# A change to a kernel

A Trainium2 kernel in raw Bass. Each change is traced through the code before it is run; then its result is given, and at the end why.

## The inputs

From the reference program:

~~~python
D_MODEL = 1024
BATCH = 1
SEQ = 256
DEPTH = 2
CTX_LEN = 256
GRID_W = 64
N_MIXERS = 2
FFN_DIM = 2816
N_FOURIER_GROUPS = 4
FOURIER_GROUP_DIM = D_MODEL // N_FOURIER_GROUPS
RET_HEADS = 4
RET_QK_DIM = D_MODEL // RET_HEADS
RET_V_DIM = 2 * D_MODEL // RET_HEADS
RET_QK_TOTAL = RET_HEADS * RET_QK_DIM
RET_V_TOTAL = RET_HEADS * RET_V_DIM
RET_IN_DIM = 2 * RET_QK_TOTAL + 2 * RET_V_TOTAL
RET_CHUNK = 128
ROPE_BASE = 10000.0
N_MOD = 9
NORM_EPS = 1e-6
N_FOURIER_LAYERS = (DEPTH + N_MIXERS - 1) // N_MIXERS
N_RET_LAYERS = DEPTH // N_MIXERS
D_FF = 2816
HG_DK = 128
HG_HEADS = D_MODEL // HG_DK
HG_DV = D_MODEL // HG_HEADS
HG_WK = HG_HEADS * HG_DK
HG_WV = HG_HEADS * HG_DV
HG_CHUNK = 64
ATT_PATTERNS = ((128, 1), (512, 4), (2048, 16))
ATT_GROUPS = 3
ATT_HEADS = 4
ATT_DH = 128
ATT_W = ATT_GROUPS * ATT_HEADS * ATT_DH
ATT_OUT = ATT_HEADS * ATT_DH
ROPE_THETA = 10000.0
EPS = 1e-6
P_IN = sum(SPLIT_SIZES)
_drawn_inputs = setup_inputs
def setup_inputs(seed=0):
    out = dict(first_inputs(seed))
    for name, value in second_inputs(seed + 1).items():
        if name != "x":
            out[name + "_2"] = value
    return out
def setup_inputs(seed=0):
    import zlib
    import numpy as np
    out = dict(_drawn_inputs(seed))
    spreads = {}
    factors = {'ada_b': 2.926,
     'norm_g': 4.055,
     'four_b': 8.0,
     'hgrn_lb_logits_2': 3.436,
     'attn_q_norm_2': 8.0,
     'attn_k_norm_2': 8.0}
    for name, (base, spread) in spreads.items():
        noise = np.random.default_rng([zlib.crc32(name.encode()), seed]).standard_normal(out[name].shape)
        drawn = base * np.exp(spread * noise) if base else spread * noise
        out[name] = __import__('jax').numpy.asarray(drawn.astype(out[name].dtype))
    for name, factor in factors.items():
        out[name] = (out[name] * factor).astype(out[name].dtype)
    return out
~~~

## The kernel

This version passes the check below. Parts that the changes do not touch are left out, as marked.

~~~python
from contextlib import ExitStack
import numpy as np
import concourse.bass as bass
from concourse import mybir
F32 = mybir.dt.float32
F32R = mybir.dt.float32r
I32 = mybir.dt.int32
ALU = mybir.AluOpType
ACT = mybir.ActivationFunctionType
AXX = mybir.AxisListType.X
ds = bass.ds
P = 128
D = 1024
DC = D // P
SEQ = 256
# ... lines 16 to 19 left out
SLOTS = 4
# ... lines 21 to 23 left out
HH = 8
AG, AH = 3, 4
# ... lines 26 to 28 left out
LEVELS = (1, 2, 4, 8, 16, 32, 64)
def constants():
# ... lines 31 to 51 left out
    lv = [s == t] + [(s // (2 * b) == t // (2 * b)) & (s % (2 * b) < b) & (t % (2 * b) >= b) for b in LEVELS]
    hmask = np.stack(lv, 1).astype(np.int32)
    f = lambda a: np.ascontiguousarray(a, dtype=np.float32)
    return dict(dft=f(dft), rope1=f(rope1), rope2=f(rope2), dist=f(dist), amask=f(amask),
                hmask=np.ascontiguousarray(hmask), ident=f(np.eye(P)))
def build(nc, A, out, stop=None):
    const = {k: nc.inline_tensor(v, name=f"const_{k}") for k, v in constants().items()}
    const = {k: (v.ap() if hasattr(v, "ap") and callable(v.ap) else v) for k, v in const.items()}
    phases, order = {}, []
    def phase(name, units, ks, blocks):
        assert units % SLOTS == 0
        first = sum(p["rounds"] for p in phases.values())
        phases[name] = dict(name=name, first=first, rounds=units // SLOTS, ks=ks, blocks=blocks)
        order.append(name)
    def columns(w, k0, ks, c0, per_round=SLOTS):
        v = w.rearrange("(k p) n -> p k n", p=P)
# ... lines 68 to 74 stand in the diff
    def ffn_phases(tag, gate, up, down):
        c0 = 0
        for half, n in enumerate(HALVES):
# ... lines 78 to 86 left out
    for l in range(DEPTH):
        for j in range(2):
            if j:
                if l == 0:
                    phase("four", DC, DC, columns(A["four_w"][0], 0, DC, 0))
                else:
# ... lines 93 to 98 left out
                    lo, hi = columns(A["ret_w_out"][0], 0, 8, 0, 2), columns(A["ret_w_out"][0], 8, 8, 0, 2)
                    phase("ret_out", 2 * DC, 8, lambda it, s, lo=lo, hi=hi: (hi if s % 2 else lo)(it, s // 2))
            ffn_phases(f"a{l}{j}", A["ffn_w_gate"][l, j], A["ffn_w_up"][l, j], A["ffn_w_down"][l, j])
    for l in range(DEPTH):
# ... lines 103 to 112 stand in the diff
        phase(f"wout{l}", 8, DC, columns(A["w_out_2"][l], 0, DC, 0))
        ffn_phases(f"b{l}1", w2[:, 0:FFN], w2[:, FFN:2 * FFN], A["ffn2_w_out_2"][l])
    steps = []
    count = dict(norm=0, ffn=0, t=0, hi=0, lo=0, sq=0, ss=0, src="x_in")
    def norm(T, gain, mod, mode):
# ... lines 118 to 133 left out
    def ffn(tag, T, mod, nrm):
        steps.append(("ffn", dict(tag=tag, f=count["ffn"], T=T, mod=mod, norm=nrm)))
# ... lines 136 to 175 stand in the diff
    for l in range(DEPTH):
# ... lines 177 to 199 left out
    with ExitStack() as ctx:
# ... lines 201 to 204 left out
        KMAX = max(HALVES)
        raw = [sb(f"raw{s}", [P, KMAX, P]) for s in range(SLOTS)]
        ident = sb("ident", [P, P])
        ones = sb("ones", [P, P])
        vec = sb("vec", [P, 3 * P])
# ... lines 210 to 212 left out
        eps = sb("eps", [P, 1])
        silu_g = [sb(f"silu_g{p}", [P, 512]) for p in range(2)]
        square = sb("square", [P, 512])
        sumsq = sb("sumsq", [P, 512])
        rstd = sb("rstd", [P, 4])
        lb = sb("lb", [P, 2, HH])
        lb1 = sb("lb1", [P, 2, HH])
# ... lines 220 to 226 left out
        ssum = sb("ssum", [P, 2])
# ... lines 228 to 233 left out
        whi = [whi_all[:, s, :, :] for s in range(SLOTS)]
        wlo = [wlo_all[:, s, :, :] for s in range(SLOTS)]
        base += 2 * 1024 * block_kib
        room = nc.sbuf_usable_end - base
        def at(name, shape, kib, dt=F32):
            size = 4 * int(np.prod(shape[1:]))
            assert kib * 1024 + size <= room, (name, kib, size, room)
            return nc.alloc_sbuf_tensor_at(name, shape, dt, offset=base + int(kib * 1024))
# ... lines 242 to 273 left out
        h2_hi = at("h2_hi", [P, KMAX, SEQ], 24, F32R)
# ... lines 275 to 306 stand in the diff
            return raw[2 * t + half][:, DC:KMAX, :]
        onehot = mod[:].rearrange("p l j k s -> p (l j k s)")[:, 0:2 * P - 1]
        bank = [ctx.enter_context(nc.psum_tensor(f"bank{i}", [P, 512], F32)) for i in range(8)]
        landed = [sem(f"landed{s}") for s in range(SLOTS)]
        hi_done = [sem(f"hi_done{s}") for s in range(SLOTS)]
        lo_done = [sem(f"lo_done{s}") for s in range(SLOTS)]
        mm_done = [sem(f"mm_done{s}") for s in range(SLOTS)]
        bank_free = [sem(f"bank_free{s}") for s in range(SLOTS)]
# ... lines 315 to 336 left out
        stat = sem("stat")
# ... lines 338 to 346 left out
        f_a, f_ae, f_aed, f_b, f_hi, f_lo = [sem(f"four_{n}") for n in ("a", "a_sb", "a_sb_dve", "b", "hi", "lo")]
# ... lines 348 to 356 stand in the diff
        out_t = sem("out_t")
# ... lines 358 to 363 left out
        next_ks = {n: (phases[order[i + 1]]["ks"] if i + 1 < len(order) else None) for i, n in enumerate(order)}
# ... lines 365 to 382 left out
            def after(self, n=None):
                self.eng.wait_ge(self.s, self.n if n is None else n)
        def rounds(eng, name, body, unroll=False):
# ... lines 386 to 409 left out
            sp.dma_start(ident[:], const["ident"]).then_inc(in_sem, 16)
# ... lines 411 to 463 left out
        def _(pe):
# ... lines 465 to 521 left out
            def pair(hi, lo, T):
                return lambda s, k: (hi[:, k, 0:T], lo[:, k, 0:T])
# ... lines 524 to 670 left out
            def do_mixer(a):
                l = a["l"]
                moving, ready = normed(a["norm"])
                attended = pair(ob_hi, ob_lo, SEQ)
# ... lines 675 to 681 stand in the diff
                                    if k0 == 0:
                                        slot_ready(s, p["first"])
# ... lines 684 to 697 left out
                def row_sum(row, last, b, sq, s_):
                    pe.matmul(bank[b][:, 0:SEQ], onehot[:, P - 1 - row:2 * P - 1 - row], sq, start=(row == 0),
                              stop=(row == last)).then_inc(s_, 1)
                def row_spread(row, b, e, rr):
                    return pe.matmul(bank[b][:, e * SEQ:(e + 1) * SEQ], ident[:, row:row + 1].to_broadcast([P, P]), rr,
                                     start=True, stop=True)
                def sum_(c):
                    if c == 0:
                        pe.wait_ge(onehot_ready, 1)
# ... lines 707 to 734 stand in the diff
                        q, kk = a_qk[:, 4 * g + hh, :], a_qk[:, 12 + 4 * g + hh, :]
                        mm = pe.matmul(bank[4][:, g * P:(g + 1) * P], q[:, 0:P], kk[:, 0:P], start=True, stop=True)
                    mm.then_inc(att["s"], 1)
                    for g in range(AG):
                        q, kk = a_qk[:, 4 * g + hh, :], a_qk[:, 12 + 4 * g + hh, :]
# ... lines 740 to 743 left out
                def turn_probs(hh):
                    n = AH * l + hh
                    pe.wait_ge(att["p"], 2 * (n + 1))
                    flat = []
                    for g in range(AG):
                        flat += [a_s[:, g * P:(g + 1) * P], a_s[:, 384 + g * SEQ:384 + g * SEQ + P]]
                    flat += [a_s[:, 384 + g * SEQ + P:384 + (g + 1) * SEQ] for g in range(AG)]
                    for i, src in enumerate(flat):
                        mm = pe.transpose(bank[4 + i // 4][:, (i % 4) * P:(i % 4 + 1) * P], src, ident[:])
                        if i in (3, 7, 8):
                            mm.then_inc(att["pt"], 1)
# ... lines 755 to 760 stand in the diff
                        pe.matmul(bank[7][:, 0:SEQ], a_v[0][:, g, hh, :], a_pt[:, g * SEQ:(g + 1) * SEQ],
                                  start=(g == 0), stop=False)
                    for g in range(AG):
# ... lines 764 to 780 stand in the diff
                    pe.wait_ge(hg["d"], 9 * (l + 1))
                    pe.wait_ge(hg["cp"], 32 * (l + 1))
                    for h in range(HH):
                        mm = pe.matmul(bank[4 + h // 4][:, (h % 4) * P:(h % 4 + 1) * P], g_d[:, h, 0:P], g_d[:, h, P:SEQ],
# ... lines 785 to 815 stand in the diff
            for kind, a in steps:
                do[kind](a)
# ... lines 818 to 827 left out
        def _(act):
# ... lines 829 to 890 left out
            def do_ffn(a):
                T = a["T"]
# ... lines 893 to 909 left out
            def do_retention(a):
                for h in range(RH):
# ... lines 912 to 923 left out
                    def values(it, s, r):
                        if h and s == 0:
                            act.wait_ge(rt["yt"], 2 * h)
                            act.wait_ge(rt["zlo"], h)
                        act.copy(r_vf[:, s, :], bank[s][:]).then_inc(rt["vf"], 1)
                        act.wait_ge(rt["vf"], 4 * h + s + 1)
                        act.nop().then_inc(bank_free[s], 1)
                    stream(f"ret_v{h}", values)
                    def gate(it, s, r):
                        if h and s == 0:
                            act.wait_ge(rt["z"], 2 * h)
                        act.activation(r_g[:, s, :], bank[s][:, 0:SEQ], ACT.Silu).then_inc(bank_free[s], 1)
                    stream(f"ret_g{h}", gate)
                    act.wait_ge(rt["var"], h + 1)
                    act.activation(rroot[:], mv[:, :, 1], ACT.Sqrt, bias=eps[:]).then_inc(rt["root"], 1)
                stream("ret_out")
            def do_mixer(a):
                l = a["l"]
                def take(dst, func):
                    def evacuate(s, k, r):
                        act.activation(dst[:, k, :], bank[s][:, 0:SEQ], func).then_inc(bank_free[s], 1)
                    return evacuate
# ... lines 946 to 952 stand in the diff
                        n = 5 * l + n0 + c // SLOTS
                        if s == 0 and n:
                            act.wait_ge(att["vt"], 2 * n)
                        act.copy(vfm[:, s, :], bank[s][:, 0:SEQ]).then_inc(att["vf"], 1)
# ... lines 957 to 964 stand in the diff
                    act.wait_ge(mm_done[s], r + 1)
                    if ph in takes:
                        takes[ph](s, SLOTS * it + s, r)
# ... lines 968 to 974 stand in the diff
                    for t in range(2):
# ... lines 976 to 1003 stand in the diff
                p = phases[f"br_a{l}"]
                for it in range(p["rounds"]):
                    r = p["first"] + it
                    for s in range(SLOTS):
# ... lines 1008 to 1010 left out
                        act.wait_ge(hg["mf"], DC * l + k + 1)
                        act.copy(m_hi[:, k, :], m_f[k % 2][:]).then_inc(hg["mhi"], 1)
# ... lines 1013 to 1018 left out
        def _(dve):
            link = Link(dve, links["dve"])
            tt, stt, tsc = dve.tensor_tensor, dve.scalar_tensor_tensor, dve.tensor_scalar
            def split_lo(s, r, ks):
                if ks is None:
                    return
                dve.wait_ge(hi_done[s], r + 1)
                tt(wlo[s][:, 0:ks, :], raw[s][:, 0:ks, :], whi[s][:, 0:ks, :].bitcast(F32),
                   ALU.subtract).then_inc(lo_done[s], 1)
# ... lines 1028 to 1160 left out
            def do_ffn(a):
                T = a["T"]
# ... lines 1163 to 1196 left out
            def do_retention(a):
# ... lines 1198 to 1259 left out
                def add(it, s, r):
# ... lines 1261 to 1264 left out
            def do_mixer(a):
                l = a["l"]
                dve.wait_ge(tab_sem, 48)
                def after_act(ph, it, s):
                    dve.wait_ge(bank_free[s], phases[f"{ph}{l}"]["first"] + it + 2)
                def unit(ph, it, s):
                    p = phases[f"{ph}{l}"]
                    r, k = p["first"] + it, SLOTS * it + s
# ... lines 1273 to 1293 stand in the diff
                    gain = (V_QN if i < 6 else V_KN) + AG * l + g
                    for c in (2 * i, 2 * i + 1):
                        after_act("att_qk", c // SLOTS, c % SLOTS)
                    dve.wait_ge(att["sp"], n + 1)
                    stt(two, two, vec[:, gain:gain + 1], bank[6][:].rearrange("p (c t) -> p c t", c=2), ALU.mult,
                        ALU.mult).then_inc(att["tk"], 1)
                    dve.wait_ge(att["tk"], n + 1)
                    if i:
                        dve.wait_ge(att["rope"], n)
# ... lines 1303 to 1311 left out
                def maxima(hh):
                    n = AH * l + hh
                    if n:
                        dve.wait_ge(att["pt"], 3 * n)
                    if hh == 0:
                        dve.wait_ge(att["rope"], 12 * (l + 1))
# ... lines 1318 to 1321 left out
                    dve.tensor_reduce(smax[:, 0, 0:1], a_s[:, 0:384], AXX, ALU.max)
                    link(dve.tensor_reduce(smax[:, 0, 1:2], a_s[:, 384:1152], AXX, ALU.max))
# ... lines 1324 to 1349 stand in the diff
                    dve.nop().then_inc(hg["d"], 1)
                def halves(tile_, b):
                    v = tile_[:].rearrange("p h t -> p (h t)").rearrange("p (n s b) -> p n s b", s=2, b=b)
                    return v[:, :, 0, :], v[:, :, 1, :]
                def decay(lv):
                    if lv == 0:
                        return
# ... lines 1357 to 1413 stand in the diff
                p = phases[f"br_a{l}"]
                for it in range(p["rounds"]):
                    r = p["first"] + it
                    for s in range(SLOTS):
# ... lines 1418 to 1427 stand in the diff
                stream(f"wout{l}", lambda it, s, r: residual(x2, s, SLOTS * it + s, SEQ, lambda k, st: 1.0), True)
            do = dict(first=do_first, norm=do_norm, ffn=do_ffn, fourier=do_fourier,
# ... lines 1430 to 1432 left out
            for i in range(4):
                dve.wait_ge(out_t, i + 1)
                t, half = i // 2, i % 2
                dve.tensor_copy(tok_out[:, t, half * 512:(half + 1) * 512], bank[4 + i][:]).then_inc(out_ready, 1)
        @block.gpsimd
        def _(pool):
# ... lines 1439 to 1462 left out
            def do_ffn(a):
                T = a["T"]
# ... lines 1465 to 1481 left out
            def do_retention(a):
                for h in range(RH):
# ... lines 1484 to 1487 left out
                    tt(z_lo[:, c, :], r_z[:], z_hi[:, c, :].bitcast(F32), ALU.subtract).then_inc(rt["zlo"], 1)
            def do_mixer(a):
                l = a["l"]
                if l == 0:
# ... lines 1492 to 1510 stand in the diff
                    do[kind](a)
# ... lines 1512 to 1515 left out
def program(nc, shapes, stop=None):
    A = {n: nc.dram_tensor(f"in_{n}", shapes[n], F32, kind="ExternalInput").ap() for n in _INS}
# ... lines 1518 to 1527 left out
~~~

## The check

Each version is built for the chip and then run in the instruction-level simulator with its race detector on. The run must end, and the outputs must be finite and agree with the reference within bounds. A version can fail by a data race, a semaphore race, a deadlock, NaN or inf, wrong values, a read of memory that it has not written, or a refusal by the build. The simulator fills memory that was never written with NaN and refuses most reads of bytes that still belong to an earlier tile.

## Change 1, to the kernel above

~~~diff
--- before.py
+++ after.py
@@ -68,7 +68,7 @@
         return lambda it, s: v[:, k0:k0 + ks, ds((per_round * it + (c0 + s)) * P, P)]
     ADA_ROWS = {"a00": [(0, j) for j in range(2, 8)], "a01": [(0, 8)] + [(1, j) for j in range(5)],
                 "a10": [(1, j) for j in range(5, NMOD)]}
-    ROW_SLOT = (2, 12, 21, 31, 40, 50)
+    ROW_SLOT = (3, 13, 22, 31, 41, 50)
     ada_units, row_number = [], {}
     def ada_source(l, j, k):
         return A["ada_w"][l][k * P:(k + 1) * P, j * D:(j + 1) * D]
@@ -103,10 +103,8 @@
         w1, w2 = A["ffn1_w_in_2"][l], A["ffn2_w_in_2"][l]
         ffn_phases(f"b{l}0", w1[:, 0:FFN], w1[:, FFN:2 * FFN], A["ffn1_w_out_2"][l])
         w = A["w_in_2"][l]
-        phase(f"att_qk{l}", 24, DC, columns(w, 0, DC, 32))
-        phase(f"att_v{l}", 12, DC, columns(w, 0, DC, 56))
-        for n, i in (("hi", 2), ("hq", 0), ("hf", 1), ("hg", 3)):
-            phase(f"{n}{l}", 8, DC, columns(w, 0, DC, 8 * i))
+        for n, units, c0 in (("hq", 8, 0), ("hf", 8, 8), ("att_qk", 24, 32), ("hi", 8, 16), ("att_v", 12, 56), ("hg", 8, 24)):
+            phase(f"{n}{l}", units, DC, columns(w, 0, DC, c0))
         phase(f"gates{l}", 16, DC, columns(w, 0, DC, 68))
         phase(f"br_b{l}", 8, AH, columns(A["w_branch_b_2"][l], 0, AH, 0))
         phase(f"br_a{l}", 8, DC, columns(A["w_branch_a_2"][l], 0, DC, 0))
@@ -136,40 +134,48 @@
         count["ffn"] += 1
         count["src"] = tag + "dn1"
     def mixer_order():
-        units = [(ph, it, s) for ph, n in (("att_qk", 6), ("att_v", 3), ("hi", 2), ("hq", 2), ("hf", 2), ("hg", 2),
+        units = [(ph, it, s) for ph, n in (("hq", 2), ("hf", 2), ("att_qk", 6), ("hi", 2), ("att_v", 3), ("hg", 2),
                                            ("gates", 4), ("br_b", 2)) for it in range(n) for s in range(SLOTS)]
         side = [[] for _ in units]
+        QK, HI, HG = 16, 40, 60
         def put(u, *item):
-            side[min(u, len(units) - 1)].append(item)
+            side[u].append(item)
+        put(QK, "keys", 0)
+        for lv in range(8):
+            u = QK + 4 * lv
+            put(u, "decay", lv)
+            put(u + 1, "totals", lv)
+            for half in range(2):
+                put(u + 2 + half, "pairs", lv, half)
+                put(u + 2 + half, "keep", lv, half)
+        put(QK + 32, "decay", 8)
+        put(QK + 34, "cross", 0)
+        for half in range(2):
+            put(QK + 35 + half, "values", half)
+            put(QK + 35 + half, "squares", half)
         for c in range(24):
-            put(max(c + 2, 4), "sum", c)
+            put(QK + c + 2, "sum", c)
             if c % 12 == 11:
-                put(c + 3, "root", c // 12)
-        for i in range(12):
-            put((15 + 2 * i) if i < 6 else (16 + 2 * i), "spread", i)
-            put((16 + 2 * i) if i < 6 else (17 + 2 * i), "rope", i)
+                put(QK + c + 2, "root", c // 12)
+        for i, u in enumerate((33, 37, 41, 45, 48, 50, 51, 53, 54, 56, 57, 59)):
+            put(u - 1, "spread", i)
+            put(u, "rope", i)
         for n in range(5):
-            put(29 + 4 * n, "turn", n)
+            put(HI + 4 * n + 4, "turn", n)
+        put(HG, "hsum", 0)
+        put(HG, "hroot", 0)
+        for j in range(4):
+            put(HG + 2 + j, "hspread", j)
+            put(HG + 9 + 2 * j, "hgate", j)
+            put(HG + 10 + 2 * j, "hout", j)
         for hh in range(AH):
-            u = 46 + 5 * hh
-            for d, kind in enumerate(("scores", "maxima", "probs", "turn_probs", "attend", "attended")):
+            u = HG + 2 + 5 * hh
+            for d, kind in ((0, "scores"), (0, "maxima"), (1, "probs"), (2, "scale"), (3, "turn_probs"), (4, "attend"),
+                            (4, "attended")):
                 put(u + d, kind, hh)
-        put(67, "keys", 0)
-        for lv in range(9):
-            u = 67 + 2 * lv
-            put(u, "decay", lv)
-            if lv < 8:
-                put(u + 1, "pairs", lv)
-                put(u + 2, "keep", lv)
-        put(84, "cross", 0)
-        put(85, "cross_out", 0)
-        put(86, "values", 0)
-        for kind in ("squares", "hsum", "hroot", "hspread", "hout"):
-            put(99, kind, 0)
         for (ph, it, s), items in zip(units, side):
             yield "unit", ph, it, s
             yield from items
-    POOL_LO = ("gates",)
     V_AB0, V_NG, V_C = 0, 72, 120
     V_AB1, V_CC, V_FIN, V_FB, V_N1, V_NM = 128, 200, 208, 216, 224, 240
     V_N2, V_LB, V_ON, V_QN, V_KN = 256, 272, 288, 304, 310
@@ -275,32 +281,33 @@
         h2_lo = at("h2_lo", [P, KMAX, SEQ], 36, F32R)
         t2_full = at("t2_full", [P, DC, SEQ], 24)
         sq_fin = at("sq_fin", [P, DC, SEQ], 32)
-        ob_hi = at("ob_hi", [P, AH, SEQ], 24, F32R)
-        ob_lo = at("ob_lo", [P, AH, SEQ], 28, F32R)
-        vfm = at("vfm", [P, 4, SEQ], 32)
-        a_qk = at("a_qk", [P, 24, SEQ], 36)
-        g_q = at("g_q", [P, HH, SEQ], 60)
-        g_pr = at("g_pr", [P, HH, SEQ], 68)
-        g_g = at("g_g", [P, HH, SEQ], 76)
-        a_s = at("a_s", [P, 1152], 84)
-        a_pt = at("a_pt", [P, 1152], 89)
-        a_sq = [at(f"a_sq{s}", [P, SEQ], 94 + s) for s in range(SLOTS)]
-        a_rr = [at(f"a_rr{u}", [P, SEQ], 98 + u) for u in range(2)]
+        g_q = at("g_q", [P, HH, SEQ], 24)
+        g_pr = at("g_pr", [P, HH, SEQ], 32)
+        g_k = at("g_k", [P, HH, SEQ], 40)
+        g_ps = at("g_ps", [P, HH, SEQ], 48)
+        g_d = at("g_d", [P, HH, SEQ], 56)
+        g_a = [at(f"g_a{j}", [P, 2, 3, P], 64 + 3 * j) for j in range(4)]
+        a_qk = at("a_qk", [P, 24, SEQ], 76)
+        vfm = at("vfm", [P, 4, SEQ], 100)
+        a_s = at("a_s", [P, 1152], 104)
+        g_rr = at("g_rr", [P, SEQ], 109)
         amask = at("amask", [P, 1152], 110)
         rope2 = at("rope2", [P, 2, SEQ], 115)
         hmask = at("hmask", [P, 8, P], 117, I32)
-        g_k = at("g_k", [P, HH, SEQ], 36)
-        g_ps = at("g_ps", [P, HH, SEQ], 44)
-        g_d = at("g_d", [P, HH, SEQ], 52)
-        g_a = [at(f"g_a{j}", [P, 2, 3, P], (84, 87, 90, 32)[j]) for j in range(4)]
-        g_rr = at("g_rr", [P, SEQ], 93)
-        gates = at("gates", [P, 16, SEQ], 94)
-        oa_hi = at("oa_hi", [P, HH, SEQ], 60, F32R)
-        oa_lo = at("oa_lo", [P, HH, SEQ], 36, F32R)
-        m_hi = at("m_hi", [P, DC, SEQ], 44, F32R)
-        m_lo = at("m_lo", [P, DC, SEQ], 52, F32R)
-        m_f = [at(f"m_f{p}", [P, SEQ], 84 + p) for p in range(2)]
-        m_t = [at(f"m_t{p}", [P, SEQ], 86 + p) for p in range(2)]
+        a_sq = [silu_g[s // 2][:, (s % 2) * SEQ:(s % 2 + 1) * SEQ] for s in range(SLOTS)]
+        a_rr = [square[:, u * SEQ:(u + 1) * SEQ] for u in range(2)]
+        g_g = at("g_g", [P, HH, SEQ], 24)
+        oa_hi = at("oa_hi", [P, HH, SEQ], 24, F32R)
+        a_pt = at("a_pt", [P, 1152], 40)
+        ob_hi = at("ob_hi", [P, AH, SEQ], 48, F32R)
+        ob_lo = at("ob_lo", [P, AH, SEQ], 52, F32R)
+        gates_a = at("gates_a", [P, DC, SEQ], 64)
+        gates_b = at("gates_b", [P, DC, SEQ], 32)
+        oa_lo = [at(f"oa_lo{i}", [P, 4, SEQ], (72, 100)[i], F32R) for i in range(2)]
+        m_hi = at("m_hi", [P, DC, SEQ], 76, F32R)
+        m_lo = at("m_lo", [P, DC, SEQ], 84, F32R)
+        m_f = [at(f"m_f{p}", [P, SEQ], 92 + p) for p in range(2)]
+        m_t = [at(f"m_t{p}", [P, SEQ], 94 + p) for p in range(2)]
         tok_out = at("tok_out", [P, 2, D], 24)
         a_v = [w[:, 0:AG, DC:KMAX, :] for w in w_f32]
         def g_v(t, half):
@@ -348,9 +355,9 @@
         rt = {k: sem(f"ret_{k}") for k in ("qk", "kctx", "vf", "vt", "v", "dm", "expo", "s", "p", "y", "var", "root",
                                            "yn", "yt", "z", "zlo")}
         att = {k: sem(f"att_{k}") for k in ("vf", "vt", "v", "sq", "ss", "rt", "rr", "sp", "tk", "rope", "s", "mx",
-                                            "ex", "p", "pt", "pte", "o", "ohi", "olo")}
+                                            "ex", "rs", "p", "pt", "pte", "o", "ohi", "olo")}
         hg = {k: sem(f"hg_{k}") for k in ("d", "mm", "cp", "x", "xe", "o", "oe", "sq", "ss", "rt", "rr", "sp",
-                                          "of", "ohi", "olo", "mf", "mhi", "mlo", "zero")}
+                                          "hm", "of", "ohi", "olo", "mf", "mhi", "mlo", "zero")}
         onehot_ready = sem("onehot_ready")
         lb_d = sem("lb_d")
         lb_exp = sem("lb_exp")
@@ -675,7 +682,7 @@
                 def unit(ph, it, s):
                     name = f"{ph}{l}"
                     p = phases[name]
-                    if name == f"att_qk{l}" and it == 0:
+                    if name == f"hq{l}" and it == 0:
                         if s == 0:
                             for k0, k1 in [(0, DC)]:
                                 for s in range(SLOTS):
@@ -707,28 +714,36 @@
                     if c == 12:
                         pe.wait_ge(att["rt"], 2 * l + 1)
                     pe.wait_ge(att["sq"], 24 * l + c + 1)
-                    row_sum(c % 12, 11, 7, a_sq[c % SLOTS][:], att["ss"])
+                    row_sum(c % 12, 11, 7, a_sq[c % SLOTS], att["ss"])
+                spreads, turns = [12 * l], [10 * l]
+                def bank6_free():
+                    if spreads[0]:
+                        pe.wait_ge(att["tk"], spreads[0])
+                    if turns[0]:
+                        pe.wait_ge(att["v"], turns[0])
                 def spread(i):
-                    n = 12 * l + i
                     pe.wait_ge(att["rr"], 2 * l + i // 6 + 1)
-                    if n:
-                        pe.wait_ge(att["tk"], n)
-                    row_spread(2 * i % 12, 6, 0, a_rr[i // 6][:])
-                    row_spread(2 * i % 12 + 1, 6, 1, a_rr[i // 6][:]).then_inc(att["sp"], 1)
+                    bank6_free()
+                    row_spread(2 * i % 12, 6, 0, a_rr[i // 6])
+                    row_spread(2 * i % 12 + 1, 6, 1, a_rr[i // 6]).then_inc(att["sp"], 1)
+                    spreads[0] += 1
                 def turn(i):
                     n = 5 * l + i
                     pe.wait_ge(att["vf"], 4 * (n + 1))
-                    if n:
-                        pe.wait_ge(att["v"], 2 * n)
+                    bank6_free()
+                    if i == 0:
+                        pe.wait_ge(att["rt"], 2 * (l + 1))
                     for t in range(2):
                         for s in range(SLOTS):
-                            mm = pe.transpose(bank[4 + t][:, s * P:(s + 1) * P], vfm[:, s, t * P:(t + 1) * P], ident[:])
+                            mm = pe.transpose(bank[6 + t][:, s * P:(s + 1) * P], vfm[:, s, t * P:(t + 1) * P], ident[:])
                         mm.then_inc(att["vt"], 1)
+                    turns[0] += 2
                 def scores(hh):
                     n = AH * l + hh
                     if hh == 0:
                         pe.wait_ge(att["rope"], 12 * (l + 1))
                         pe.wait_ge(att["v"], 10 * (l + 1))
+                        pe.wait_ge(hg["oe"], 4 * (l + 1))
                     if n:
                         pe.wait_ge(att["pte"], 3 * n)
                     for g in range(AG):
@@ -755,6 +770,8 @@
                 def attend(hh):
                     n = AH * l + hh
                     pe.wait_ge(att["pte"], 3 * (n + 1))
+                    if hh == 0:
+                        pe.wait_ge(hg["hm"], 4 * (l + 1))
                     if n:
                         pe.wait_ge(att["olo"], n)
                     for g in range(AG):
@@ -764,17 +781,17 @@
                         mm = pe.matmul(bank[7][:, P:SEQ], a_v[1][:, g, hh, :],
                                        a_pt[:, 768 + g * P:768 + (g + 1) * P], start=False, stop=(g == AG - 1))
                     mm.then_inc(att["o"], 1)
-                def pairs(lv):
+                def pairs(lv, half):
                     pe.wait_ge(hg["d"], 9 * l + lv + 1)
-                    if lv == 0:
-                        pe.wait_ge(att["olo"], AH * (l + 1))
-                    for b in range(4):
-                        if lv:
-                            pe.wait_ge(hg["cp"], 32 * l + 4 * (lv - 1) + b + 1)
+                    for b in (2 * half, 2 * half + 1):
+                        if half or lv:
+                            pe.wait_ge(hg["cp"], 32 * l + 4 * lv + b - 1)
+                        elif l:
+                            pe.wait_ge(att["pte"], 3 * AH * l)
                         for i in range(4):
                             h, c = 2 * b + i // 2, i % 2
                             kk, q = (g_k, g_q) if lv == 0 else (g_d, g_d)
-                            mm = pe.matmul(bank[4 + b][:, i * P:(i + 1) * P], kk[:, h, c * P:(c + 1) * P],
+                            mm = pe.matmul(bank[4 + b % 2][:, i * P:(i + 1) * P], kk[:, h, c * P:(c + 1) * P],
                                            q[:, h, c * P:(c + 1) * P], start=True, stop=True)
                         mm.then_inc(hg["mm"], 1)
                 def cross(_):
@@ -785,31 +802,39 @@
                                        start=True, stop=True)
                         if h % 4 == 3:
                             mm.then_inc(hg["x"], 1)
-                def values(_):
-                    pe.wait_ge(hg["xe"], 4 * (l + 1))
-                    for h in range(HH):
-                        o = (h % 2) * SEQ
-                        pe.matmul(bank[4 + h // 2][:, o:o + SEQ], g_v(0, h // 4)[:, h % 4, :],
-                                  g_a[h // 2][:, h % 2, 0:2, :], start=True, stop=False)
-                        mm = pe.matmul(bank[4 + h // 2][:, o + P:o + SEQ], g_v(1, h // 4)[:, h % 4, :],
-                                       g_a[h // 2][:, h % 2, 2, :], start=False, stop=True)
+                def values(half):
+                    if half == 0:
+                        pe.wait_ge(hg["xe"], 4 * (l + 1))
+                        pe.wait_ge(att["v"], 10 * l + 4)
+                    for h in range(4 * half, 4 * half + 4):
+                        j, o = h // 2, (h % 2) * SEQ
+                        if half and h % 2 == 0:
+                            pe.wait_ge(hg["oe"], 4 * l + j - 1)
+                        pe.matmul(bank[4 + j % 2][:, o:o + SEQ], g_v(0, h // 4)[:, h % 4, :],
+                                  g_a[j][:, h % 2, 0:2, :], start=True, stop=False)
+                        mm = pe.matmul(bank[4 + j % 2][:, o + P:o + SEQ], g_v(1, h // 4)[:, h % 4, :],
+                                       g_a[j][:, h % 2, 2, :], start=False, stop=True)
                         if h % 2:
                             mm.then_inc(hg["o"], 1)
                 def hsum(_):
                     pe.wait_ge(hg["oe"], 4 * l + 4)
+                    pe.wait_ge(att["v"], turns[0])
                     for h in range(HH):
-                        row_sum(h, HH - 1, 4, g_pr[:, h, :], hg["ss"])
-                def hspread(_):
-                    pe.wait_ge(hg["rr"], l + 1)
-                    for j in range(4):
-                        row_spread(2 * j, 4 + (j + 1) % 4, 0, g_rr[:])
-                        row_spread(2 * j + 1, 4 + (j + 1) % 4, 1, g_rr[:]).then_inc(hg["sp"], 1)
+                        row_sum(h, HH - 1, 7, g_pr[:, h, :], hg["ss"])
+                def hspread(j):
+                    if j == 0:
+                        pe.wait_ge(hg["rr"], l + 1)
+                    else:
+                        pe.wait_ge(hg["hm"], 4 * l + j)
+                    row_spread(2 * j, 7, 0, g_rr[:])
+                    row_spread(2 * j + 1, 7, 1, g_rr[:]).then_inc(hg["sp"], 1)
                 steps_ = dict(unit=unit, sum=sum_, spread=spread, turn=turn, scores=scores, turn_probs=turn_probs,
                               attend=attend, pairs=pairs, cross=cross, values=values, hsum=hsum, hspread=hspread)
                 for kind, *args in mixer_order():
                     if kind in steps_:
                         steps_[kind](*args)
-                linear(f"br_a{l}", pair(oa_hi, oa_lo, SEQ), SEQ, lambda k: [(hg["olo"], 4 * l + k // 2 + 1)])
+                linear(f"br_a{l}", lambda s, k: (oa_hi[:, k, :], oa_lo[k // 4][:, k % 4, :]), SEQ,
+                       lambda k: [(hg["olo"], 4 * l + k // 2 + 1)])
                 linear(f"wout{l}", pair(m_hi, m_lo, SEQ), SEQ, lambda k: [(hg["mlo"], DC * l + k + 1)])
             do = dict(first=do_first, norm=do_norm, ffn=do_ffn, fourier=do_fourier,
                       retention=do_retention, mixer=do_mixer)
@@ -946,7 +971,7 @@
                 def take_qk(s, c, r):
                     if 24 * l + c >= SLOTS:
                         act.wait_ge(att["ss"], 24 * l + c - SLOTS + 1)
-                    act.activation(a_sq[s][:], bank[s][:, 0:SEQ], ACT.Square).then_inc(att["sq"], 1)
+                    act.activation(a_sq[s], bank[s][:, 0:SEQ], ACT.Square).then_inc(att["sq"], 1)
                     act.copy(a_qk[:, c, :], bank[s][:, 0:SEQ]).then_inc(bank_free[s], 1)
                 def take_values(n0):
                     def evacuate(s, c, r):
@@ -957,8 +982,11 @@
                         act.wait_ge(att["vf"], 4 * n + s + 1)
                         act.nop().then_inc(bank_free[s], 1)
                     return evacuate
-                takes = dict(att_qk=take_qk, att_v=take_values(0), hi=take_values(3), hq=take(g_q, ACT.Silu),
-                             hf=take(g_pr, ACT.Sigmoid), hg=take(g_g, ACT.Silu), gates=take(gates, ACT.Sigmoid))
+                def take_gates(s, k, r):
+                    dst = gates_a[:, k, :] if k < DC else gates_b[:, k - DC, :]
+                    act.activation(dst, bank[s][:, 0:SEQ], ACT.Sigmoid).then_inc(bank_free[s], 1)
+                takes = dict(att_qk=take_qk, hi=take_values(0), att_v=take_values(2), hq=take(g_q, ACT.Silu),
+                             hf=take(g_pr, ACT.Sigmoid), hg=take(g_g, ACT.Silu), gates=take_gates)
                 def unit(ph, it, s):
                     p = phases[f"{ph}{l}"]
                     r = p["first"] + it
@@ -968,7 +996,7 @@
                     split_hi(s, r + 1, p["ks"] if it + 1 < p["rounds"] else next_ks[p["name"]])
                 def root_(u):
                     act.wait_ge(att["ss"], 24 * l + 12 * (u + 1))
-                    act.activation(a_rr[u][:], bank[7][:, 0:SEQ], ACT.Sqrt, scale=1.0 / P, bias=eps[:])\
+                    act.activation(a_rr[u], bank[7][:, 0:SEQ], ACT.Sqrt, scale=1.0 / P, bias=eps[:])\
                         .then_inc(att["rt"], 1)
                 def probs(hh):
                     act.wait_ge(att["mx"], AH * l + hh + 1)
@@ -976,28 +1004,45 @@
                         c = slice(0, 384) if t == 0 else slice(384, 1152)
                         act.activation(a_s[:, c], a_s[:, c], ACT.Exp, scale=float(P) ** -0.5, bias=smax[:, 1, t:t + 1],
                                        accum_out=ssum[:, t:t + 1]).then_inc(att["ex"], 1)
+                def scale(hh):
+                    act.wait_ge(att["rs"], AH * l + hh + 1)
+                    act.wait_ge(att["ex"], 2 * (AH * l + hh + 1))
+                    for t in range(2):
+                        c = slice(0, 384) if t == 0 else slice(384, 1152)
+                        act.activation(a_s[:, c], a_s[:, c], ACT.Copy, scale=ssum[:, t:t + 1]).then_inc(att["p"], 1)
+                def turn(i):
+                    n = 5 * l + i
+                    for t in range(2):
+                        act.wait_ge(att["vt"], 2 * n + t + 1)
+                        dst = g_v(t, i) if i < 2 else a_v[t][:, i - 2, :, :]
+                        act.copy(dst, bank[6 + t][:].rearrange("p (c e) -> p c e", c=4)).then_inc(att["v"], 1)
+                def turn_probs(hh):
+                    n = AH * l + hh
+                    for i, (c0, c1) in enumerate(((0, 512), (512, 1024), (1024, 1152))):
+                        act.wait_ge(att["pt"], 3 * n + i + 1)
+                        act.copy(a_pt[:, c0:c1], bank[4 + i][:, 0:c1 - c0]).then_inc(att["pte"], 1)
                 def attended(hh):
                     act.wait_ge(att["o"], AH * l + hh + 1)
                     act.copy(ob_hi[:, hh, :], bank[7][:, 0:SEQ]).then_inc(att["ohi"], 1)
-                def cross_out(_):
+                def cross(_):
                     for j in range(4):
                         act.wait_ge(hg["x"], 2 * l + j // 2 + 1)
                         act.copy(g_a[j][:, :, 1, :], bank[4 + j // 2][:].rearrange("p (h t) -> p h t", h=4)
                                  [:, 2 * (j % 2):2 * (j % 2) + 2, :]).then_inc(hg["xe"], 1)
-                def squares(_):
-                    for j in range(4):
+                def squares(half):
+                    for j in (2 * half, 2 * half + 1):
                         act.wait_ge(hg["o"], 4 * l + j + 1)
-                        act.activation(g_pr[:, 2 * j:2 * j + 2, :], bank[4 + j][:].rearrange("p (h t) -> p h t", h=2),
-                                       ACT.Square).then_inc(hg["sq"], 1)
+                        two = bank[4 + j % 2][:].rearrange("p (h t) -> p h t", h=2)
+                        act.activation(g_pr[:, 2 * j:2 * j + 2, :], two, ACT.Square)
+                        act.copy(g_d[:, 2 * j:2 * j + 2, :], two).then_inc(hg["oe"], 1)
                 def hroot(_):
                     act.wait_ge(hg["ss"], HH * (l + 1))
-                    act.activation(g_rr[:], bank[4][:, 0:SEQ], ACT.Sqrt, scale=1.0 / P, bias=eps[:]).then_inc(hg["rt"], 1)
-                def hout(_):
-                    for j in range(4):
-                        act.wait_ge(hg["of"], 4 * l + j + 1)
-                        act.copy(oa_hi[:, 2 * j:2 * j + 2, :], g_d[:, 2 * j:2 * j + 2, :]).then_inc(hg["ohi"], 1)
-                steps_ = dict(unit=unit, root=root_, probs=probs, attended=attended, cross_out=cross_out,
-                              squares=squares, hroot=hroot, hout=hout)
+                    act.activation(g_rr[:], bank[7][:, 0:SEQ], ACT.Sqrt, scale=1.0 / P, bias=eps[:]).then_inc(hg["rt"], 1)
+                def hout(j):
+                    act.wait_ge(hg["of"], 4 * l + j + 1)
+                    act.copy(oa_hi[:, 2 * j:2 * j + 2, :], g_d[:, 2 * j:2 * j + 2, :]).then_inc(hg["ohi"], 1)
+                steps_ = dict(unit=unit, root=root_, probs=probs, scale=scale, turn=turn, turn_probs=turn_probs,
+                              attended=attended, cross=cross, squares=squares, hroot=hroot, hout=hout)
                 for kind, *args in mixer_order():
                     if kind in steps_:
                         steps_[kind](*args)
@@ -1273,21 +1318,14 @@
                     dve.wait_ge(mm_done[s], r + 1)
                     if ph == "hf":
                         after_act(ph, it, s)
-                        tsc(g_pr[:, k, :], g_pr[:, k, :], lb1[:, l, k:k + 1], lb[:, l, k:k + 1], ALU.mult, ALU.add)
+                        link(tsc(g_pr[:, k, :], g_pr[:, k, :], lb1[:, l, k:k + 1], lb[:, l, k:k + 1], ALU.mult, ALU.add))
                     if ph == "br_b":
                         after_act("gates", 2 + it, s)
-                        tt(gates[:, DC + k, :], bank[s][:, 0:SEQ], gates[:, DC + k, :], ALU.mult).then_inc(bank_free[s], 1)
-                    if ph not in POOL_LO:
-                        split_lo(s, r + 1, p["ks"] if it + 1 < p["rounds"] else next_ks[p["name"]])
-                def turn(i):
-                    n = 5 * l + i
-                    for t in range(2):
-                        dve.wait_ge(att["vt"], 2 * n + t + 1)
-                        dst = a_v[t][:, i, :, :] if i < 3 else g_v(t, i - 3)
-                        dve.tensor_copy(dst, bank[4 + t][:].rearrange("p (c e) -> p c e", c=4)).then_inc(att["v"], 1)
+                        tt(gates_b[:, k, :], bank[s][:, 0:SEQ], gates_b[:, k, :], ALU.mult).then_inc(bank_free[s], 1)
+                    split_lo(s, r + 1, p["ks"] if it + 1 < p["rounds"] else next_ks[p["name"]])
                 def root_(u):
                     dve.wait_ge(att["rt"], 2 * l + u + 1)
-                    dve.reciprocal(a_rr[u][:], a_rr[u][:]).then_inc(att["rr"], 1)
+                    dve.reciprocal(a_rr[u], a_rr[u]).then_inc(att["rr"], 1)
                 cos = rope2[:, 0, :].unsqueeze(1)
                 def rope(i):
                     n, two, g = 12 * l + i, a_qk[:, 2 * i:2 * i + 2, :], (2 * i % 12) // 4
@@ -1324,26 +1362,16 @@
                     link.after()
                     tsc(smax[:, 1, :], smax[:, 0, :], -float(P) ** -0.5, None, ALU.mult).then_inc(att["mx"], 1)
                 def probs(hh):
-                    n = AH * l + hh
-                    dve.wait_ge(att["ex"], 2 * (n + 1))
-                    link(dve.reciprocal(ssum[:], ssum[:]))
-                    link.after()
-                    tsc(a_s[:, 0:384], a_s[:, 0:384], ssum[:, 0:1], None, ALU.mult).then_inc(att["p"], 1)
-                    tsc(a_s[:, 384:1152], a_s[:, 384:1152], ssum[:, 1:2], None, ALU.mult).then_inc(att["p"], 1)
-                def turn_probs(hh):
-                    n = AH * l + hh
-                    for i, (c0, c1) in enumerate(((0, 512), (512, 1024), (1024, 1152))):
-                        dve.wait_ge(att["pt"], 3 * n + i + 1)
-                        dve.tensor_copy(a_pt[:, c0:c1], bank[4 + i][:, 0:c1 - c0]).then_inc(att["pte"], 1)
+                    dve.wait_ge(att["ex"], 2 * (AH * l + hh + 1))
+                    dve.reciprocal(ssum[:], ssum[:]).then_inc(att["rs"], 1)
                 def attended(hh):
                     dve.wait_ge(att["ohi"], AH * l + hh + 1)
                     tt(ob_lo[:, hh, :], bank[7][:, 0:SEQ], ob_hi[:, hh, :].bitcast(F32), ALU.subtract)\
                         .then_inc(att["olo"], 1)
                 def keys(_):
-                    for ph in ("hq", "hg"):
-                        for s in range(SLOTS):
-                            after_act(ph, 1, s)
-                    dve.wait_ge(hg["zero"], l + 1)
+                    for s in range(SLOTS):
+                        after_act("hq", 1, s)
+                    link.after()
                     link(dve.memset(g_ps[:], 1.0))
                     link(tsc(g_k[:], g_pr[:], -1.0, 1.0, ALU.mult, ALU.add))
                     link.after()
@@ -1357,57 +1385,64 @@
                     b = 1 << (lv - 1)
                     (ql, qr), (kl, kr), (prl, prr) = halves(g_q, b), halves(g_k, b), halves(g_pr, b)
                     (psl, psr), (dl, dr) = halves(g_ps, b), halves(g_d, b)
-                    n = HH * SEQ // (2 * b)
-                    dve.wait_ge(hg["mm"], 32 * l + 4 * lv)
+                    if lv > 1:
+                        dve.wait_ge(hg["mm"], 32 * l + 4 * lv)
                     link.after()
                     if b == 1:
                         dve.tensor_copy(dl, kl)
                     else:
                         tt(dl, kl, psl, ALU.mult)
                     tt(dr, qr, prr, ALU.mult).then_inc(hg["d"], 1)
-                    if b < P:
-                        total_r = prr[:, :, b - 1:b].broadcast_to([P, n, b])
-                        total_l = prl[:, :, b - 1:b].broadcast_to([P, n, b])
-                        if b == 1:
-                            link(dve.tensor_copy(psl, prr))
-                        else:
-                            link(tt(psl, psl, total_r, ALU.mult))
-                        link.after()
-                        link(tt(prr, prr, total_l, ALU.mult))
-                def keep(lv):
-                    for j in range(4):
+                def totals(lv):
+                    if lv == 0:
+                        return
+                    b = 1 << (lv - 1)
+                    (prl, prr), (psl, _) = halves(g_pr, b), halves(g_ps, b)
+                    n = HH * SEQ // (2 * b)
+                    total_r = prr[:, :, b - 1:b].broadcast_to([P, n, b])
+                    total_l = prl[:, :, b - 1:b].broadcast_to([P, n, b])
+                    dve.wait_ge(hg["d"], 9 * l + lv + 1)
+                    if b == 1:
+                        link(dve.tensor_copy(psl, prr))
+                    else:
+                        link(tt(psl, psl, total_r, ALU.mult))
+                    link.after()
+                    link(tt(prr, prr, total_l, ALU.mult))
+                def keep(lv, half):
+                    if lv == 0 and half == 0:
+                        dve.wait_ge(hg["zero"], l + 1)
+                    for j in (2 * half, 2 * half + 1):
                         dve.wait_ge(hg["mm"], 32 * l + 4 * lv + j + 1)
                         dve.copy_predicated(
                             g_a[j][:, :, 0:3:2, :],
                             hmask[:, lv:lv + 1, :].unsqueeze(1).broadcast_to([P, 2, 2, P]),
-                            bank[4 + j][:].rearrange("p (h c t) -> p h c t", h=2, c=2)).then_inc(hg["cp"], 1)
-                def squares(_):
-                    for j in range(4):
-                        dve.wait_ge(hg["sq"], 4 * l + j + 1)
-                        dve.tensor_copy(g_d[:, 2 * j:2 * j + 2, :],
-                                        bank[4 + j][:].rearrange("p (h t) -> p h t", h=2)).then_inc(hg["oe"], 1)
+                            bank[4 + j % 2][:].rearrange("p (h c t) -> p h c t", h=2, c=2)).then_inc(hg["cp"], 1)
                 def hroot(_):
                     dve.wait_ge(hg["rt"], l + 1)
                     dve.reciprocal(g_rr[:], g_rr[:]).then_inc(hg["rr"], 1)
-                    dve.wait_ge(hg["oe"], 4 * l + 4)
-                    for k in range(HH):
+                def hspread(j):
+                    two = slice(2 * j, 2 * j + 2)
+                    if j == 0:
+                        dve.wait_ge(hg["oe"], 4 * l + 4)
+                    dve.wait_ge(hg["sp"], 4 * l + j + 1)
+                    tt(g_d[:, two, :], g_d[:, two, :],
+                       bank[7][:].rearrange("p (h t) -> p h t", h=2), ALU.mult).then_inc(hg["hm"], 1)
+                def hgate(j):
+                    if j == 0:
+                        for s in range(SLOTS):
+                            after_act("hg", 1, s)
+                        dve.wait_ge(hg["hm"], 4 * l + 4)
+                    for k in (2 * j, 2 * j + 1):
                         gain = V_ON + HH * l + k
-                        link(stt(g_d[:, k, :], g_d[:, k, :], vec[:, gain:gain + 1], g_g[:, k, :], ALU.mult, ALU.mult))
-                def hout(_):
-                    link.after()
-                    for j in range(4):
-                        two = slice(2 * j, 2 * j + 2)
-                        dve.wait_ge(hg["sp"], 4 * l + j + 1)
-                        tt(g_d[:, two, :], g_d[:, two, :],
-                           bank[4 + (j + 1) % 4][:].rearrange("p (h t) -> p h t", h=2), ALU.mult).then_inc(hg["of"], 1)
-                    for j in range(4):
-                        two = slice(2 * j, 2 * j + 2)
-                        dve.wait_ge(hg["ohi"], 4 * l + j + 1)
-                        tt(oa_lo[:, two, :], g_d[:, two, :], oa_hi[:, two, :].bitcast(F32), ALU.subtract)\
-                            .then_inc(hg["olo"], 1)
-                steps_ = dict(unit=unit, turn=turn, root=root_, rope=rope, maxima=maxima, probs=probs,
-                              turn_probs=turn_probs, attended=attended, keys=keys, decay=decay, keep=keep,
-                              squares=squares, hroot=hroot, hout=hout)
+                        i = stt(g_d[:, k, :], g_d[:, k, :], vec[:, gain:gain + 1], g_g[:, k, :], ALU.mult, ALU.mult)
+                    i.then_inc(hg["of"], 1)
+                def hout(j):
+                    dve.wait_ge(hg["ohi"], 4 * l + j + 1)
+                    tt(oa_lo[j // 2][:, 2 * (j % 2):2 * (j % 2) + 2, :], g_d[:, 2 * j:2 * j + 2, :],
+                       oa_hi[:, 2 * j:2 * j + 2, :].bitcast(F32), ALU.subtract).then_inc(hg["olo"], 1)
+                steps_ = dict(unit=unit, root=root_, rope=rope, maxima=maxima, probs=probs, attended=attended,
+                              keys=keys, decay=decay, totals=totals, keep=keep, hroot=hroot, hspread=hspread,
+                              hgate=hgate, hout=hout)
                 for kind, *args in mixer_order():
                     if kind in steps_:
                         steps_[kind](*args)
@@ -1418,10 +1453,10 @@
                         k = SLOTS * it + s
                         n = DC * l + k
                         dve.wait_ge(mm_done[s], r + 1)
-                        tt(m_t[k % 2][:], bank[s][:, 0:SEQ], gates[:, k, :], ALU.mult).then_inc(bank_free[s], 1)
+                        tt(m_t[k % 2][:], bank[s][:, 0:SEQ], gates_a[:, k, :], ALU.mult).then_inc(bank_free[s], 1)
                         split_lo(s, r + 1, p["ks"] if it + 1 < p["rounds"] else next_ks[p["name"]])
                         dve.wait_ge(bank_free[s], r + 2)
-                        tt(m_f[k % 2][:], m_t[k % 2][:], gates[:, DC + k, :], ALU.add).then_inc(hg["mf"], 1)
+                        tt(m_f[k % 2][:], m_t[k % 2][:], gates_b[:, k, :], ALU.add).then_inc(hg["mf"], 1)
                         dve.wait_ge(hg["mhi"], n + 1)
                         tt(m_lo[:, k, :], m_f[k % 2][:], m_hi[:, k, :].bitcast(F32), ALU.subtract)\
                             .then_inc(hg["mlo"], 1)
@@ -1492,19 +1527,10 @@
                     link(pool.memset(onehot, 0.0))
                     link.after()
                     pool.memset(onehot[:, P - 1:P], 1.0).then_inc(onehot_ready, 1)
-                pool.wait_ge(att["o"], AH * (l + 1))
+                pool.wait_ge(stat, a["norm"]["n"] + 1)
                 for j in range(4):
                     i = pool.memset(g_a[j][:], 0.0)
                 i.then_inc(hg["zero"], 1)
-                for kind, *args in mixer_order():
-                    if kind == "unit" and args[0] in POOL_LO:
-                        ph, it, s = args
-                        p = phases[f"{ph}{l}"]
-                        r, ks = p["first"] + it, (p["ks"] if it + 1 < p["rounds"] else next_ks[p["name"]])
-                        pool.wait_ge(lo_done[s], r + 1)
-                        pool.wait_ge(hi_done[s], r + 2)
-                        tt(wlo[s][:, 0:ks, :], raw[s][:, 0:ks, :], whi[s][:, 0:ks, :].bitcast(F32),
-                           ALU.subtract).then_inc(lo_done[s], 1)
             do = dict(norm=do_norm, ffn=do_ffn, retention=do_retention, mixer=do_mixer)
             for kind, a in steps:
                 if kind in do:
~~~

### Trace

**Step 1. Hunks in order.**
- `ROW_SLOT` gets new positions.
- Phase order becomes hq, hf, att_qk, hi, att_v, hg, gates, with the same column offsets per phase.
- `mixer_order` is rewritten; `POOL_LO` goes.
- Buffers move in the area from 24 KiB up. `a_sq` and `a_rr` become slices of `silu_g` and `square`; `oa_lo` and gates split in two.
- Semaphores `att_rs` and `hg_hm` are added.
- PE: first unit is hq; `bank6_free`; `turn` uses banks 6 and 7; `pairs`, `values` use banks 4 and 5; `hsum`, `hspread` use bank 7.
- ACT: `scale`, `turn`, `turn_probs`, `cross` and copying `squares` arrive.
- DVE: `totals`, `hgate` arrive; the gates' low split returns to it.
- Pool: the `g_a` clear waits on `stat`; its split loop goes.

**Step 2. Unit numbers.** Four units a round gives hq 0–7, hf 8–15, att_qk 16–39, hi 40–47, att_v 48–59, hg 60–67, gates 68–83, br_b 84–91. `QK, HI, HG = 16, 40, 60` agree. The largest `put` is attended of head 3 at 60+2+15+4 = 81, below 92, so dropping the `min` loses no item.

**Step 3. Space and aliases.** Each `g_a` is 2·3·128·4 = 3072 bytes, so the four fill 64–76. `a_qk` fills 76–100, `vfm` 100–104, `a_s` 104–108.5, `g_rr` 109–110. The highest end, `hmask` at 121, is unmoved. Does `a_pt` at 40 overwrite live `g_k`? `scores(0)` waits `hg["oe"]` at 4(l+1), which lies after the last decay and `values`. Does `g_g` at 24 overwrite live `g_q`? ACT writes it at unit 60, after `squares` waited for `values`, which followed `cross` and `hg["d"]` at 9(l+1). Both close. `gates_b` over `g_pr` comes at unit 76, after `hroot` waited for all eight `hsum` rows.

**Step 4. The pair chain in banks 4 and 5.** When `half or lv`, `pairs(lv, half)` waits `cp` at 32l+4lv+b−1. For lv=0, b=2 that is 1, the keep of j=0 from bank 4. For lv=3, b=0 it is 11, the keep of lv=2, j=2, bank 4. For lv=7, b=3 it is 30, the keep of j=1, bank 5. All three name the previous occupant. `decay` for lv=2 waits `mm` 8, the last read of `g_d` by lv=1. `totals` waits for its own decay's `d` before changing `g_pr` and `g_ps`, and decay 8 takes `link.after()`. The clear of `g_a` reaches DVE through `hg["zero"]` in the first `keep`.

**Step 5. The row sums.** `take_qk` at unit 16+c waits `ss` for sum c−4, listed at unit 14+c. PE reaches that first. Root 0 stands at 29, root 1 at 41, and the first spreads using them at 32 and 50. No cycle there.

**Step 6. Can turn 0 meet its waits?** Its place is `put(HI + 4 * n + 4, "turn", n)`, that is 44. The tuple gives rope 3 the place 45, so `put(u - 1, "spread", i)` puts spread 3 at 44. The spread loop precedes the turn loop, so PE's list at 44 is unit 44, spread 3, turn 0.

For l=0, spreads 0, 1, 2 stand at 32, 36, 40, and ropes 0, 1, 2 at 33, 37, 41. Spread 3 enters `bank6_free` with `spreads[0]` = 3 and waits `tk` 3, which rope 2 supplies. It then does `spreads[0] += 1`, giving 4. Turn 0 waits `vf` 4, met by ACT units 40–43, then calls `bank6_free` and waits `tk` 4.

The fourth `tk` comes only from `.then_inc(att["tk"], 1)` in DVE's rope 3, at 45. DVE must first finish units 44 and 45.

**Step 7. What does DVE unit 44 wait for?** Unit 44 is hi, it=1, s=0. DVE waits `mm_done[0]`, which PE's unit 44 gives. Then, now for every phase, `split_lo(s, r + 1, ...)` runs; the next round is att_v, so its ks is DC, not None. Inside, `dve.wait_ge(hi_done[s], r + 1)` with that argument asks for `hi_done[0]` at r+2. This is the increment of the split that ACT makes by `split_hi(s, r + 1, ...)` at the end of its own unit 44. The body of `split_hi` is left out, but its call is printed, and the removed Pool code waited for the same r+2.

**Step 8. What does ACT unit 44 wait for?** Before `split_hi` comes `takes[ph](s, SLOTS * it + s, r)`. For hi this is `take_values(0)`: c = 4, n = 5·0 + 0 + 1 = 1, s = 0. So `if s == 0 and n: act.wait_ge(att["vt"], 2 * n)` asks for `vt` 2. Only PE's `turn` increments `vt`, once per t, so 2 needs the whole of turn 0.

The ring: PE turn 0 needs `tk` 4 from DVE rope 3; DVE stands at unit 44, needing `hi_done[0]` from ACT unit 44; ACT stands at `vt` 2 from PE turn 0. Could one link be met otherwise? `tk` gains one per rope, and only three ropes precede unit 44 on DVE. `vt` starts at 0 and nothing earlier raises it. Every wait stands on its engine's single instruction stream, and the Trainium skill (architecture page) says each engine has its own stream and program counter, meeting the others only through semaphores. No stream can step past its wait, so the cycle holds on every schedule.

**Step 9. Was it possible before?** The old `turn` stood at 29+4n and waited only `vf` and `v`, in banks 4 and 5. It did not look at `tk`, so ACT's `vt` wait hung on no DVE rope. The new sharing of bank 6 adds that edge. Turn 1 shows the same shape: spread 4 at 47 makes the count 5, rope 4 stands at 48 after DVE unit 48, and ACT unit 48 waits `vt` 4.

**Step 10. The rest, briefly.** `hspread(j)` waits `hm` 4l+j before reusing bank 7, and `attend(0)` waits `hm` 4(l+1). `hsum` waits `v` at `turns[0]`, after turn 4 has left bank 7. `scale` reads `ssum` only after `rs`. The copies of banks 6 and 7 now sit on ACT, which may read PSUM. The effect of `ROW_SLOT` lies in lines left out; nothing is concluded from it.

**Step 11. Weighing.** The moved buffers and the pair chain closed wherever printed lines reach. The three-engine ring at unit 44 of the first mixer layer is certain, and nothing printed fails before it. Expected: the run stops in the first mixer, with PE waiting on `att_tk`, DVE on `hi_done[0]` and ACT on `att_vt`.

Verdict before the run: it deadlocks (chance of passing: 4 in 100).

### Result

The version deadlocked.

~~~text
DeadlockException: Deadlock detected!
simulate(): machine quiescent with 8 timeline(s) still parked — deadlock:
  Core 0: PE waits for DVE, DVE waits for ACT, ACT waits for PE.
  The program has branches, so an instruction said to be still to come may never run.
  Core 0: PE is stuck at I-13790 (EventSemaphore, just before kernel.py:738): att_tk (Sem203) is 3 and must be >= 4. DVE I-27884 (TensorScalarPtr, kernel.py:1336) would add 1, but comes 9 instructions after I-27869, where DVE is stuck; 20 more instructions would add to it.
  Core 0: DVE is stuck at I-27869 (TensorTensor, kernel.py:1071): hi_done0 (Sem104) is 105 and must be >= 106. ACT I-23324 (TensorCopy, kernel.py:859) would add 1, but comes 2 instructions after I-23320, where ACT is stuck; 65 more instructions would add to it.
  Core 0: ACT is stuck at I-23320 (TensorCopy, kernel.py:981): att_vt (Sem196) is 0 and must be >= 2. PE I-13794 (Matmult, kernel.py:738) would add 1, but comes 4 instructions after I-13790, where PE is stuck; 19 more instructions would add to it.
  Core 0: SP is stuck at I-30836 (FusedRegOps, just before kernel.py:447): lo_done0 (Sem108) is 105 and must be >= 106. DVE I-27869 (TensorTensor, kernel.py:1071) would add 1, but DVE is stuck at it; 65 more instructions would add to it.
  Core 0: PL is stuck at I-30384 (TensorTensor, kernel.py:1494): bank_free0 (Sem116) is 105 and must be >= 120. ACT I-23322 (EventSemaphore, just before kernel.py:859) would add 1, but comes 1 instruction after I
~~~

## Trying a fix

Steps 6 to 8 found this ring: PE stands at att_tk 3 of 4, DVE at hi_done0 105 of 106, ACT at att_vt 0 of 2. Turns 1, 2 and 3 repeat it. Each turn must precede both the next value round and the spread listed beside it. The PL line is cut.

~~~diff
--- before.py
+++ after.py
@@ -158,9 +158,9 @@
             if c % 12 == 11:
                 put(QK + c + 2, "root", c // 12)
+        for n in range(5):
+            put(HI + 4 * n + 3, "turn", n)
         for i, u in enumerate((33, 37, 41, 45, 48, 50, 51, 53, 54, 56, 57, 59)):
             put(u - 1, "spread", i)
             put(u, "rope", i)
-        for n in range(5):
-            put(HI + 4 * n + 4, "turn", n)
         put(HG, "hsum", 0)
         put(HG, "hroot", 0)
~~~

Turns stand at 43, 47, 51, 55, 59 and wait for tk 3, 4, 7, 9, 12, from ropes at 41, 45, 51, 54, 59. The ropes at 51 and 59 follow DVE units whose ACT units have no vt wait. Bank 7 is free: root 1 stands at 41. Spreads then wait for ACT copies listed no later than themselves. The main risk is a fault in the attention or branch part, which the deadlock hid. Chance of passing: 77 in 100.

The patched version passed the check.

The run confirms, in the simulator and not on a chip, that the ring is gone. The patch cures it: no wait is loosened. It gives up the one unit between a round's last value and its turn. "Each turn must precede" is too broad: turn 4 at 60 stood in no ring, and turn 0 could stay at 44, ahead of spread 3. Moving the ropes earlier is another place to mend.

## Why change 1 failed

The deciding rule is in the code: each engine runs its list in order and stops at a wait. The architecture page gives each engine its own stream, meeting others only through semaphores, so a chip would hang too (not run).

Before the change, the turns used banks 4 and 5, apart from the spreads' bank 6. The ropes that PE's earlier spreads needed stood early enough in DVE's list.

The trace in hindsight. Steps 6 to 8 decided it, and their unit numbers and counts hold.

Step 10 is false in "`hspread(j)` waits `hm` 4l+j": for j = 0 it waits `hg["rr"]` l+1. Step 11's "closed wherever printed lines reach" overstates: the move of `a_sq` and `a_rr` into `silu_g` and `square` was never tested, and most of the FFN code is left out.

Step 9's "hung on no DVE rope" is too broad: the old `turn` named no `tk`, but on PE it stood at 29 behind spread 6 at 28, which waits `tk` 6. That increment, from rope 5, stood at 26 on DVE, early enough. Step 1 lists `cross` among ACT's arrivals, but it is the old `cross_out` renamed.

Step 9's second ring, turn 1 with rope 4 at 48, is real. The patched version puts turn 1 at 47, ahead of spread 4. Step 7 relied on the unseen body of `split_hi`; the message confirms its increment. The patched version's pass answers for the open aliases in the simulator only.

To carry over. When a change makes two interleaved jobs share a PSUM bank, count for each wait which increments precede it in every engine's own list. Here a spread listed before a turn needs its rope placed ahead of the unit that waits for that turn. At unit 44, listing the turn before the spread also breaks the ring, and so would removing any other edge of it, such as the shared bank.
